# A change to a kernel

A Trainium2 kernel in raw Bass. Each change is traced through the code before it is run; then its result is given, and at the end why.

## The inputs

From the reference program:

~~~python
D_MODEL = 1024
BATCH = 1
SEQ = 256
DEPTH = 2
N_A = DEPTH // 2
N_B = DEPTH - N_A
LRU_WIDTH = D_MODEL
LRU_HEADS = 8
LRU_BLOCK = LRU_WIDTH // LRU_HEADS
LRU_CONV = 4
LRU_C = 8.0
N_HEADS = 8
HEAD_DIM = D_MODEL // N_HEADS
Q_BLOCK = 128
D_FF = 3 * D_MODEL
FFN_CONV = 3
DN_ALPHA = (2 * DEPTH) ** 0.25
DN_BETA = (8 * DEPTH) ** -0.25
LN_EPS = 1e-5
GRID_W = 64
CTX_LEN = 256
A_GROUPS = 4
A_GROUP_DIM = 128
A_WIDTH = A_GROUPS * A_GROUP_DIM
B_WIDTH = 512
CONV_WIDTH = 31
CONV_PAD = (CONV_WIDTH - 1) // 2
AB_IN = A_WIDTH + 2 * B_WIDTH
AB_MIX = A_WIDTH + B_WIDTH
C_HEADS = 4
C_KV_HEADS = 2
C_GROUP = C_HEADS // C_KV_HEADS
C_HEAD_DIM = 128
C_WIDTH = C_HEADS * C_HEAD_DIM
C_KV_WIDTH = C_KV_HEADS * C_HEAD_DIM
D_HEADS = 4
D_NOPE = 128
D_ROPE = 64
D_V = 128
Q_LORA = 384
KV_LORA = 256
D_WIDTH = D_HEADS * D_V
CD_IN = C_WIDTH + 2 * C_KV_WIDTH + Q_LORA + KV_LORA + D_ROPE
CD_MIX = C_WIDTH + D_WIDTH
ROPE_THETA = 10000.0
N_GROUPS = 4
EXPERTS_PER_GROUP = 8
TOP_K = 2
def setup_inputs(seed=0):
    out = dict(first_inputs(seed))
    for name, value in second_inputs(seed + 1).items():
        if name != "x":
            out[name + "_2"] = value
    return out
def setup_inputs(seed=0):
    import zlib
    import numpy as np
    out = dict(_drawn_inputs(seed))
    spreads = {}
    factors = {'lru_b_in': 3.617,
     'lru_conv_b': 4.266,
     'lru_b_gates': 8.0,
     'lru_b_out': 6.014,
     'ffn_conv_b': 6.565,
     'ctx_2': 3.014,
     'norm_mix_g_2': 3.889,
     'conv_b_2': 7.22,
     'conv_norm_g_2': 5.1,
     'q_norm_g_2': 8.0,
     'k_norm_g_2': 8.0,
     'cq_norm_g_2': 8.0,
     'ckv_norm_g_2': 8.0,
     'router_grp_b_2': 8.0,
     'router_exp_b_2': 5.64}
    for name, (base, spread) in spreads.items():
        noise = np.random.default_rng([zlib.crc32(name.encode()), seed]).standard_normal(out[name].shape)
        drawn = base * np.exp(spread * noise) if base else spread * noise
        out[name] = __import__('jax').numpy.asarray(drawn.astype(out[name].dtype))
    for name, factor in factors.items():
        out[name] = (out[name] * factor).astype(out[name].dtype)
    return out
~~~

## The kernel

This version passes the check below. Parts that the changes do not touch are left out, as marked.

~~~python
from contextlib import ExitStack
import numpy as np
import concourse.bass as bass
from concourse import mybir
ALU = mybir.AluOpType
ACT = mybir.ActivationFunctionType
AX = mybir.AxisListType
F32 = mybir.dt.float32
BF16 = mybir.dt.bfloat16
I32 = mybir.dt.int32
ds = bass.ds
P = 128
D = 1024
KT = D // P
S = 256
N2 = 2 * S
NH = 8
FF = 3 * D
CH = 512
# ... lines 20 to 22 left out
MSLOTS = 6
MOD_SLOT = 7
PAIRS = 7
# ... lines 26 to 29 left out
B = 64
NTOK = [2 * S, S]
NBLK = [2 * (((2 * n + NE * B) // B + 1) // 2) for n in NTOK]
# ... lines 33 to 35 left out
GRID_W = 64
MIXED = range(2, 2 * PAIRS)
N_MIX = len(MIXED)
WIDE = range(2 * PAIRS - 4, 2 * PAIRS)
N_WIDE = len(WIDE)
STATIC, HEAVY, LIGHT = 4, 96, 32
# ... lines 42 to 54 left out
TAB = {}
# ... lines 56 to 66 left out
    order, base, room = [], [], []
    for turn in range(NE // 2):
# ... lines 69 to 88 left out
    both = lambda a: a.reshape(2, P, S).transpose(1, 0, 2).reshape(P, 2 * S)
    put("cos_l", both(np.cos(ang)))
    put("sin_l", both(-np.sin(ang)))
    row, col = (l // GRID_W).astype(np.float32), (l % GRID_W).astype(np.float32)
# ... lines 93 to 106 left out
    put("iota", np.tile(p, (P, 1)).astype(np.float64))
# ... lines 108 to 113 left out
    order, base, room = places()
    put("order", np.concatenate([np.tile(order, (NE, 1)), order[:, None]], 1).astype(np.float64))
# ... lines 116 to 123 left out
        self.eng, self.sem, self.n, self.turn, self.per, self.start = eng, sem, 0, None, 0, 0
# ... lines 125 to 136 left out
        self.turn, self.per, self.start = turn, per, self.n
    def end_loop(self, turns=None):
        assert self.n - self.start == self.per, (self.n - self.start, self.per)
        self.turn = None
        if turns is not None:
            self.n = self.start + self.per * turns
def build(nc, a):
    ctx = ExitStack()
    with ctx:
        def sb(name, shape, dt=F32):
            return ctx.enter_context(nc.sbuf_tensor(name, shape, dt))
        def sem(name):
            return ctx.enter_context(nc.semaphore(name))
# ... lines 150 to 152 left out
        X = sb("X", [P, KT, N2])
        H, S3 = (ring[:, MSLOTS + j, :].rearrange("p (k n) -> p k n", k=KT) for j in range(2))
        S1 = sb("S1", [P, KT, N2])
        S2 = sb("S2", [P, KT, N2])
        vec = sb("vec", [P, NVEC])
        tab = sb("tab", [P, NTAB])
        std = sb("std", [P, 2, N2])
        modv = sb("modv", [P, 2, 48, 2])
# ... lines 161 to 165 left out
        rt = sb("rt", [P, 1024])
# ... lines 167 to 171 left out
        T = ctx.enter_context(nc.psum_tensor("T", [P, 8, 512], F32))
        def tabv(name, n, off=0, rows=P):
            return tab[0:rows, TAB[name] + off:TAB[name] + off + n]
        def vc(name, i=0, n=1):
            return vec[:, VEC[name] + i:VEC[name] + i + n]
        ident, ones = tabv("ident", P), tabv("ones", P)
        def flat(t):
            return t[:, :, :].rearrange("p a n -> p (a n)")
# ... lines 180 to 193 left out
        slot_of, nth, prev, _users = [], [], [], {}
# ... lines 195 to 228 left out
        u0, n_units = {}, 0
        for name, n in [("lru_x", 4), ("lru_y0", 1), ("gates", 8), ("lru_y1", 3), ("lru_out", 4),
                        ("att", 12 + 3 * NH), ("attn_out", 4), ("in_ab", 12), ("dft1", 8), ("dft2", 4), ("out_ab", 8),
                        ("rows_ctx", 4), ("lgT0", 1), ("logit0", 1), ("rows0", 4), ("rank0", 2), ("comb0", 8),
# ... lines 233 to 239 stand in the diff
            return T[:, u % 4, 0:n]
# ... lines 241 to 247 left out
        def read(eng, u):
            eng.wait_ge(free[u % 4], u // 4 + 1)
# ... lines 250 to 279 left out
        f_gate, mod_red = sem("f_gate"), sem("mod_red")
        at_ln, at_l, at_e, at_w0, at_w = sem("at_ln"), sem("at_l"), sem("at_e"), sem("at_w0"), sem("at_w")
        gs_ready = sem("gs_ready")
        c_sq, c_ms, c_std, c_nrm, c_ready = sem("c_sq"), sem("c_ms"), sem("c_std"), sem("c_nrm"), sem("c_ready")
        u_zero, x_gate, lg_ctx = sem("u_zero"), sem("x_gate"), sem("lg_ctx")
        n_sq, n_ms, n_std, n_nrm, h_ready = sem("n_sq"), sem("n_ms"), sem("n_std"), sem("n_nrm"), sem("h_ready")
        ln_rs, ln_bc, n_rs, n_bc = sem("ln_rs"), sem("ln_bc"), sem("n_rs"), sem("n_bc")
        yc_ready, yn_ready, yb_ready = sem("yc_ready"), sem("yn_ready"), sem("yb_ready")
        act_own, dve_own = sem("act_own"), sem("dve_own")
        s_out = sem("s_out")
# ... lines 290 to 296 stand in the diff
        so_a, so_m, so_e, so_n = sem("so_a"), sem("so_m"), sem("so_e"), sem("so_n")
        so_b, so_t, so_c, so_o = sem("so_b"), sem("so_t"), sem("so_c"), sem("so_o")
        spare_landed = sem("spare_landed")
        sc_done = (32 * PAIRS, 16 * (N_MIX + 1), 16 * (N_WIDE + 1))
# ... lines 301 to 306 stand in the diff
            return (n // 2, n % 2) if n < 8 else (4 + 2 * ((n - 8) // 4) + n % 2, (n - 8) // 2 % 2)
        def logits(l):
            return T[:, 4:4 + TT[l] // 2, :].rearrange("p b (t e) -> p (b t) e", t=2)[:, :, 0:36]
# ... lines 310 to 339 left out
        yb = part(S1, 3072, 2, 512)
        xgT, sg, hm, hT = part(S1, 0, 8, P), part(S1, 1024, 2, 256), part(S1, 1536, 2, 256), part(S1, 2048, 2, 256)
        onehot = part(S1, 2560, 4, P)
        gwT, y_last = part(S1, 0, 512), part(S1, 3072, D)
# ... lines 344 to 353 left out
        def spare(c):
            if c == 0:
                return X[:, :, S:N2]
            return tab[:, TAB["dft_d"]:TAB["dft_d"] + 2 * D].rearrange("p (k n) -> p k n", n=S)
# ... lines 358 to 363 stand in the diff
            def released(c):
# ... lines 365 to 376 left out
            def static(c):
                if prev[c] is not None:
                    released(prev[c])
                src = chunks[c]
                k, n = src.shape[1], src.shape[2]
                sp_.dma_start(slot(c, k, n), src).then_inc(w_landed[slot_of[c]], 16)
            def ffn(l):
# ... lines 384 to 388 left out
                def load(i, p, j):
                    src = (up[:, :, ds(i * (2 * CH) + p * CH, CH)], up[:, :, ds(i * (2 * CH) + (p * CH + FF), CH)],
# ... lines 391 to 482 left out
                def turn(i, at, sems_, first_down=0, parts=(False, False), refill=True, ahead=None, nth_part=None):
                    if refill:
                        gate_up_at(expert_of(i + 1, 0), at, sems_)
                    a0, b0 = expert_of(i, 0), expert_of(i, 1)
                    if nth_part is not None:
                        refill_in_parts(nth_part, b0, 3, (r["landed"][3], r["landed"][4]), 2 * i + 2)
                    else:
                        gate_up(i, b0)
                    if parts[0]:
                        down_rest(i, 0, a0)
                    elif first_down is not None:
                        down(i, 0, a0 if first_down == 0 else expert_of(i + 1, 0))
                    if ahead is not None:
                        refill_in_parts(ahead, expert_of(i + 2, 0), *((MSLOTS, odd) if ahead == 2 else (0, even)), 2 * i + 3)
                    if parts[1]:
                        down_rest(i, 1, b0)
                    else:
                        down(i, 1, b0)
# ... lines 501 to 556 left out
        def _(pe):
# ... lines 558 to 575 left out
            def quarter_sums(x, n, start, stop, bank_=7):
                for q in range(4):
                    ins = pe.matmul(T[32 * q:32 * q + 32, bank_, 0:n // 4], ones[:, 0:32], x[:, q * n // 4:(q + 1) * n // 4],
                                    start=start, stop=stop)
                return ins
# ... lines 581 to 585 left out
            def keep_busy(n, bank_=5):
                for _ in range(n):
                    pe.matmul(T[:, bank_, :], zb[:, 0:P], zb[:, :], start=True, stop=True)
# ... lines 589 to 609 left out
            def layer_norm(i):
# ... lines 611 to 617 left out
                if i % 2 == 0:
                    for b in range(4):
                        ins = pe.matmul(T[:, 4 + b, :], zb[:, 0:P], zb[:, :], start=True, stop=False,
                                        skip_group_check=True)
# ... lines 622 to 630 left out
            def ffn(l):
                base = c0[f"ffn{l}"]
                with pe.Fori(0, NJ // 2) as i:
                    for p in range(2):
# ... lines 635 to 669 left out
                        down(1)
# ... lines 671 to 687 stand in the diff
            def rows_turned(u, j, v):
# ... lines 689 to 694 left out
            def route(l):
# ... lines 696 to 712 left out
                for t in range(tt):
                    at = t // 2 * B
# ... lines 715 to 725 left out
                pe.matmul(bank(u)[:, 0:tt * NE], tabv("before", P), rt[:, 0:tt * NE], start=True, stop=False,
                          skip_group_check=True)
# ... lines 728 to 751 left out
            def experts(l):
                t0 = first_turn(pe, l)
# ... lines 754 to 761 stand in the diff
                            sort_rows(l)
                        for t in range(TT[l]):
                            ins = pe.matmul(T[:, 6 + k // 4, (k % 4) * P:(k % 4 + 1) * P],
                                            hrow[:, t, k * P:(k + 1) * P], onehot[:, t, :],
                                            start=(t == 0), stop=(t == TT[l] - 1))
                    ins.then_inc(r["tr"], 1)
                def up(i, s, at, sems_, nth_, done="m_full", in_parts=False, came=None):
                    for j in range(2):
                        pe.wait_ge(sems_[j], 16 * nth_)
                    if came is not None:
                        pe.wait_ge(early_came[came], 96 * (l + 1))
                    pe.wait_ge(r["xT"], 2 * i + (s + 2))
                    w = ring[:, at:at + 2, :]
                    for k in range(KT):
                        for c in range(2):
                            ins = pe.matmul(T[c * B:(c + 1) * B, s, :].rearrange("p (g n) -> p g n", g=2),
                                            xgT[:, k, s * B:(s + 1) * B],
                                            w[:, :, k * CH + c * 256:k * CH + (c + 1) * 256],
                                            start=(k == 0), stop=(k == KT - 1))
# ... lines 781 to 786 stand in the diff
                    row = (B, HEAVY)[j]
# ... lines 788 to 793 left out
                def down_small(i, j):
                    pe.wait_ge(r["landed"][3 * j + 2], 16 * i + 16)
                    pe.wait_ge(r["m_act"], 2 * i + 2)
# ... lines 797 to 811 left out
                def down(i, s, elsewhere=False, home=0, last=True):
# ... lines 813 to 822 left out
                    for f in range(MJ):
                        off = (f % 2) * P + (f // 2) * B
                        for n in range(2):
                            out = T[n * B:(n + 1) * B, 4 + s, :]
                            w = (part_home[l] if f < home else wd)[:, f, n * 512:(n + 1) * 512]
                            if elsewhere:
                                at = 4 * (f % 2) + 2 * n
                                out, w = out.rearrange("p (a n) -> p a n", a=2), spare(f // 2)[:, at:at + 2, :]
                            ins = pe.matmul(out, hT[:, s, off:off + B], w, start=(f == 0), stop=(f == MJ - 1))
                    if last:
                        ins.then_inc(r["y_full"], 1)
                for j in range(4):
                    read(pe, u0[f"rows{l}"] + j)
                even, odd, second = r["a_even"][2 * l:2 * l + 2], r["a_odd"][2 * l:2 * l + 2], (r["landed"][3], r["landed"][4])
                turn_tokens(t0, k_sort=(3, 6)[l])
                sort_tables(l)
                up(t0, 0, 0, even, 1, in_parts=True)
                pe.wait_ge(r["planned"], l + 1)
                ql = final_turn(pe, l, 0)
# ... lines 842 to 856 stand in the diff
                        up(i + 1, 0, at, sems_, nth_, in_parts=next_in_parts, came=came[1])
                    if not down_early:
# ... lines 859 to 913 stand in the diff
                        ins = pe.matmul(out[:, t * P:(t + 1) * P], g0[:, 2 * v + t, k * P:(k + 1) * P], ident,
                                        start=False, stop=False, skip_group_check=True)
                    return ins
                def from_last(v, k, out, start):
                    pe.wait_ge(r["y_last"], 3 * l + 2 + k // 4)
                    return pe.matmul(out, y_last[:, k * P:(k + 1) * P], gwT[:, v * S:(v + 1) * S],
                                     start=start, stop=False, skip_group_check=True)
                pe.wait_ge(r["gw_out"], l + 1)
# ... lines 922 to 1279 left out
                dense(c, 4, lambda k: kt8(oo, k), u0["out_cd"] + 2 * j, S)
# ... lines 1281 to 1288 stand in the diff
            A = nc.scalar.activation
# ... lines 1290 to 1294 left out
            def ln_root(i):
                act.wait_ge(ln_var, i + 1)
                A(std[:, 0, 0:S // 4], T[:, LN_VAR[i], 0:S // 4], ACT.Sqrt, scale=1.0 / D, bias=LN_EPS).then_inc(ln_std, 1)
# ... lines 1298 to 1305 left out
            def ffn(l):
                nc.scalar.preload_act_table(ACT.Gelu_apprx_tanh)
                with act.Fori(0, NJ // 2) as i:
                    for t, m in ((t, t % 4) for t in range(8)):
                        for h in range(2):
# ... lines 1311 to 1315 left out
                            A(hab[:, m % 2, h, :], T[:, 2 * (m % 2) + h, 0:S], ACT_F,
                              scale=vec[:, ds(i * 8 + (VEC["ffn_conv_w"] + cw), 1)],
# ... lines 1318 to 1325 stand in the diff
                      ACT.Square).then_inc(n_sq, 1)
            def norm_root(r, k_tiles=KT, n=N2):
                act.wait_ge(n_ms, r + 1)
                A(std[:, 0, 0:n // 4], T[:, 7, 0:n // 4], ACT.Sqrt, scale=1.0 / (k_tiles * P), bias=RMS_EPS).then_inc(n_std, 1)
            def norm_shift(shift, n=N2, out=H, v0=0):
                l, w, q = shift
                for k in range(KT):
                    act.wait_ge(n_nrm, 8 * q + k + 1)
                    for v in range(v0, v0 + n // S):
# ... lines 1335 to 1343 stand in the diff
                if shift is not None:
                    norm_shift(shift, n)
# ... lines 1346 to 1349 left out
            def route(l):
# ... lines 1351 to 1358 left out
                A(rt[:, 992:992 + 5 * tt], rt[:, 992:992 + 5 * tt], ACT.Exp).then_inc(r["gx"], 1)
            def experts(l):
                nc.scalar.preload_act_table(ACT.Silu)
                act.wait_ge(r["planned"], l + 1)
                t0 = first_turn(act, l)
# ... lines 1364 to 1373 stand in the diff
                def gate_a(i, q):
                    act.wait_ge(r["a_up"], q + (N_WIDE * l + 1 - WIDE.start))
                    A(sg[:, 0, :], T[:, 0, 0:256], ACT.Silu).then_inc(r["sg_a"], 1)
                def gate_small(i, j):
                    act.wait_ge(r["m_full"], 2 * i + (j + 3))
                    A(sg[:, 1, j * P:(j + 1) * P], T[:, 1, 256 * j:256 * j + P], ACT.Silu).then_inc(r["sg"], 1)
# ... lines 1380 to 1385 stand in the diff
                        act.wait_ge(r["y_sc"][s], 16 + sc_done[s] * l)
                    act.wait_ge(r["y_full"], 2 * i + (s + 3))
                    A(yb[:, s, :], T[:, 4 + s, :], ACT.Copy).then_inc(r["m_act"], 1)
                    handed(i, s)
                def hand_over_mixed(q, s, wide):
                    i = t0 + q
                    if s == 0:
                        act.wait_ge(r["y_sc"][0], 16 * q + sc_done[0] * l)
                        if wide:
                            act.wait_ge(r["y_sc"][2], 16 * q + (sc_done[2] * l + 16 - 16 * WIDE.start))
# ... lines 1396 to 1406 left out
                def store(q, s):
# ... lines 1408 to 1414 left out
                    at = nc.s_assert_within(q, 2 * PAIRS, NBLK[l] // 2 - 1, skip_runtime_bounds_check_because=
# ... lines 1416 to 1419 left out
                def gate_next(q, wide_next):
                    if wide_next:
                        gate_a(t0 + q + 1, q + 1)
                        gate_small(t0 + q + 1, 0)
                    else:
                        gate(t0 + q + 1, 0)
                def turn(q):
                    gate(t0 + q, 1)
                    hand_over(q, 0)
                    gate_next(q, False)
                    hand_over(q, 1)
                def mixed_turn(q, wide, wide_next):
                    gate_small(t0 + q, 1)
# ... lines 1433 to 1438 stand in the diff
                with act.Fori(2, WIDE.start - 1) as q:
                    mixed_turn(q, False, False)
                mixed_turn(WIDE.start - 1, False, True)
                with act.Fori(WIDE.start, WIDE.stop - 1) as q:
# ... lines 1443 to 1463 left out
                act.sem_inc(r["m_act"], 2)
# ... lines 1465 to 1637 left out
                    heads_out(n - 1)
# ... lines 1639 to 1646 stand in the diff
            V = nc.vector
            STT = V.scalar_tensor_tensor
            def layer_norm(i):
# ... lines 1650 to 1654 left out
                V.reciprocal(std[:, 1, 0:S // 4], std[:, 0, 0:S // 4]).then_inc(ln_rs, 1)
# ... lines 1656 to 1798 left out
            def norm(r, gain, n=N2, out=H):
                norm_rs(r, n)
                norm_scale(r, gain, n, out)
# ... lines 1802 to 1820 left out
                    V.tensor_scalar(oh, tabv("iota", P), rel[:, t:t + 1], None, ALU.is_equal)\
# ... lines 1822 to 1835 left out
                    dve.sem_inc(r["xT"], 1)
# ... lines 1837 to 1893 left out
                V.tensor_scalar(eq, tabv("order", NE, 0, NE), rcol, None, ALU.is_equal)
                V.tensor_copy(rt[:, 544:544 + n], bank(u, n)).then_inc(free[u % 4], 1)
                dve.wait_ge(r["rank_row"], l + 1)
                V.tensor_scalar(eq_t, T[0:NE, 3, 0:NE], tabv("order", 1, NE, NE), None, ALU.is_equal).then_inc(r["eqs"], 1)
# ... lines 1898 to 1956 left out
            def rows_of_blocks():
                to, m = rt[:, 544:544 + 4 * PAIRS + 2 * N_MIX], 4 * PAIRS
                held = rt[:, NE:2 * NE]
                own.mark(V.tensor_scalar(to[:, 0:m], held[:, 0:m], tabv("row_at", 1), float(2 ** 20), ALU.is_le, ALU.mult))
                for j in range(2):
                    n1 = own.mark(V.tensor_scalar(
                        to[:, m + j * N_MIX:m + (j + 1) * N_MIX],
                        held[:, 4:m].rearrange("p (q s) -> p s q", s=2)[:, j, :], tabv("row_at", 1, 1 + j), float(2 ** 20),
                        ALU.is_le, ALU.mult))
                own.wait(n1)
                own(V.tensor_tensor(to, to, tabv("home", m + 2 * N_MIX), ALU.add))
                V.tensor_copy(rows_to, to).then_inc(r["y_to"], 1)
# ... lines 1969 to 1980 left out
            def experts(l):
                t0 = first_turn(dve, l)
                ql = final_turn(dve, l, 0)
                tl = t0 + ql
                def gated(i, s):
                    dve.wait_ge(r["sg"], 2 * i + (s + 1))
                    paired = lambda v: v.rearrange("p (q a) -> p a q", a=2)
                    V.tensor_tensor(hm[:, s, :].rearrange("p (a q) -> p a q", a=2), paired(sg[:, s, :]),
                                    paired(T[:, s, 256:512]), ALU.mult).then_inc(r["hm"], 1)
                def hidden(i, s):
                    dve.wait_ge(r["hT_full"], 2 * i + (s + 1))
                    V.tensor_copy(hT[:, s, :], T[:, 2, 0:256]).then_inc(r["hT"], 1)
                tt, nx = TT[l], (NBLK[l] - NE) // 2
                def rows_in_y():
                    late, bound = rt[:, 968:968 + nx], rt[:, 976:977]
                    own(V.tensor_scalar(late, tab[:, TAB["iota"]:TAB["iota"] + nx], 2.0, rt[:, 816 + NE - 1:816 + NE],
                                        ALU.mult, ALU.is_lt))
                    own(V.tensor_reduce(bound, late, AX.X, ALU.add))
                    own(V.tensor_scalar(bound, bound, float(P), float(P * (NE // 2 - 1)), ALU.mult, ALU.add))
                    for k in range(2):
                        at, kept, moved = rt[:, 688 + 4 * k:688 + 4 * k + tt], rt[:, 980:980 + tt], rt[:, 984:984 + tt]
                        own(V.tensor_scalar(kept, at, bound, None, ALU.is_ge))
                        own(V.tensor_scalar(moved, at, -1.0, float(NO_ROW), ALU.mult, ALU.add))
                        own(V.tensor_tensor(moved, moved, kept, ALU.mult))
                        own(V.tensor_tensor(moved, moved, at, ALU.add))
                        V.tensor_copy(dst[:, 0:tt, k], moved).then_inc(r["dest"], 1)
                        dve.wait_ge(r["dest"], 2 * l + k + 1)
                def next_rows(i):
                    V.tensor_scalar(rel, rel, -float(P), None, ALU.add).then_inc(r["oh_own"], 1)
                    dve.wait_ge(r["oh_own"], i * 5 + (5 - l))
                    rows(l, i, 5 - l)
                def gated_small(i, j):
# ... lines 2013 to 2039 stand in the diff
                    V.tensor_tensor(hm[:, 0, :].rearrange("p (a q) -> p a q", a=2), paired(sg[:, 0, :]),
                                    paired(T[:, 0, 256:512]), ALU.mult)
                    gated_small(i, 0)
                def mixed_turn(q, wide):
                    i = t0 + q
                    next_rows(i)
                    if wide:
                        gated_wide(i, q)
                        dve.wait_ge(r["hT_full"], 2 * i + 1)
                        V.tensor_copy(flat(hT)[:, 0:3 * P], T[:, 2, 0:3 * P]).then_inc(r["hT"], 1)
                    else:
# ... lines 2051 to 2068 stand in the diff
                                        ALU.is_equal, ALU.mult))
                    own(V.tensor_scalar(other, tabv("iota", P), rel[:, 4 + t:5 + t], rt[:, 744 + t:745 + t],
                                        ALU.is_equal, ALU.mult))
                    ins = V.tensor_tensor(onehot[:, t, :], onehot[:, t, :], other, ALU.add)
                ins.then_inc(r["gw"], 1)
                gated(tl, 1)
                hidden(tl, 1)
            def combine(l):
# ... lines 2077 to 2372 left out
                ins.then_inc(free[u % 4], 1)
# ... lines 2374 to 2380 stand in the diff
            pool.wait_ge(s_tab, 16)
            for dst_, src in (
                (X[:, :, S:N2], a["ctxT"].rearrange("(k p) n -> p k n", p=P)),
# ... lines 2384 to 2386 left out
            ):
                pool.dma_start(dst_, src).then_inc(s_late, 16)
            pool.wait_ge(x_ready, 24)
            pool.memset(flat(S2)[:, 0:4 * 2 * (S + 2 * PADC)], 0.0).then_inc(u_zero, 1)
# ... lines 2391 to 2401 left out
            def moe(l):
# ... lines 2403 to 2427 left out
                for t in range(tt):
                    for k in range(2):
                        pool.indirect_dma_start((g0, g1)[k][:, t, :], None, y_rows,
# ... lines 2431 to 2437 stand in the diff
    import concourse.bacc as _bacc
# ... lines 2439 to 2441 left out
    def tiles(v):
# ... lines 2443 to 2468 left out
~~~

## The check

Each version is built for the chip and then run in the instruction-level simulator with its race detector on. The run must end, and the outputs must be finite and agree with the reference within bounds. A version can fail by a data race, a semaphore race, a deadlock, NaN or inf, wrong values, a read of memory that it has not written, or a refusal by the build. The simulator fills memory that was never written with NaN and refuses most reads of bytes that still belong to an earlier tile.

## Change 1, to the kernel above

~~~diff
--- before.py
+++ after.py
@@ -233,7 +233,7 @@
                         ("in_cd", 6), ("ss_qk", 4), ("in_cd2", 3), ("rope_c", 3), ("in_cd3", 2), ("ss", 2), ("uq", 3),
                         ("ukv_k", 4), ("rope_d", 3), ("ukv_v", 4),
                         ("out_cd", 4),
-                        ("lgT1", 1), ("logit1", 1), ("rows1", 4), ("rank1", 2), ("comb1", 4)]:
+                        ("lgT1", 1), ("logit1", 1), ("rows1", 4), ("rank1", 2)]:
             u0[name] = n_units
             n_units += n
         def bank(u, n=2 * S):
@@ -290,7 +290,7 @@
         r = {k: sem(k) for k in (
             "ge", "gx", "m_ready", "dest", "planned", "listed", "zeroed", "m_full", "sg", "hm", "hT_full", "hT", "xT", "tr",
             "y_full", "m_act", "oh", "a_up", "sg_a", "ranked", "rank_row", "eqs", "sorted", "oh_own", "y_to", "y_all", "cb", "gw", "gw_full", "gw_out", "y_last")}
-        for k, n in (("a_even", 4), ("a_odd", 4), ("y_out", 2), ("y_sc", 3), ("y_st", 4), ("cg", 4)):
+        for k, n in (("a_even", 4), ("a_odd", 4), ("y_out", 1), ("y_sc", 3), ("y_st", 2), ("cg", 4)):
             r[k] = sems(k, n)
         r["landed"] = {m: sem(f"landed{m}") for m in range(2, MSLOTS)}
         cd_sq, cd_qk, cd_n, cd_rot = sem("cd_sq"), sem("cd_qk"), sem("cd_n"), sem("cd_rot")
@@ -301,6 +301,9 @@
         LATE, LATE_N = max(NBLK) + 2, max(NBLK) // 2 - 2 * PAIRS
         early_read, early_came = sem("early_read"), sems("early_came", 5)
         part_landed = sems("part_landed", 2)
+        cmb_full, cmb_free, gw_own = sem("cmb_full"), sem("cmb_free"), sem("gw_own")
+        PLAIN, NARROW, BROAD = range(3)
+        gws = flat(std).rearrange("p (a n) -> p a n", a=4)
         block = ctx.enter_context(nc.Block())
         N_CONST, N_LATE = 1, 5
         def head(n):
@@ -358,6 +361,7 @@
         part_home = (tabv("cos_l", D).rearrange("p (f n) -> p f n", f=1), part(S2, 2048, 2, D))
         TT = [NTOK[l] // P for l in range(2)]
         nsq0 = [0, 4, 6, 10, 14, 18, 22]
+        LAST_ADDED = (0, 2, 1, 3)
         ACT_F = ACT.Identity
         @block.sync
         def _(sp_):
@@ -671,17 +675,18 @@
                         up(3)
                         down(2)
                         down(3)
-            def norm_sums(r, k_tiles=KT, n=N2, sq=S1, off=0):
+            def norm_sums(r, k_tiles=KT, n=N2, sq=S1, off=0, pairs=None):
+                order = [2 * j + i for j in pairs or range(k_tiles // 2) for i in range(2)]
                 for k in range(k_tiles):
                     if k % 2 == 0:
                         pe.wait_ge(n_sq, nsq0[r] + k // 2 + 1)
-                    ins = quarter_sums(sq[:, off + k, 0:n], n, k == 0, k == k_tiles - 1)
+                    ins = quarter_sums(sq[:, off + order[k], 0:n], n, k == 0, k == k_tiles - 1)
                 ins.then_inc(n_ms, 1)
             def norm_spread(r, n=N2):
                 pe.wait_ge(n_rs, r + 1)
                 spread(n).then_inc(n_bc, 1)
-            def norm(r, k_tiles=KT, n=N2, sq=S1, off=0):
-                norm_sums(r, k_tiles, n, sq, off)
+            def norm(r, k_tiles=KT, n=N2, sq=S1, off=0, pairs=None):
+                norm_sums(r, k_tiles, n, sq, off, pairs)
                 keep_busy(6)
                 norm_spread(r, n)
                 keep_busy(6)
@@ -754,8 +759,10 @@
                 if l == 0:
                     pe.sem_inc(r["m_full"], 2)
                     pe.sem_inc(r["y_full"], 2)
-                def turn_tokens(i, k_sort=None):
+                def turn_tokens(i, k_sort=None, added=None):
                     pe.wait_ge(r["xT"], 2 * i + 1)
+                    if added is not None:
+                        pe.wait_ge(cmb_free, added)
                     pe.wait_ge(r["oh"], i + 1)
                     for k in range(KT):
                         if k == k_sort:
@@ -781,6 +788,39 @@
                         if in_parts and k in (1, 3, 5):
                             ins.then_inc(early_read, 1)
                     ins.then_inc(r[done], 1)
+                def rows_weights(q, i, prev):
+                    pe.wait_ge(r["gw"], q + 1)
+                    pe.wait_ge(r["m_act"], 2 * i + 2)
+                    homes = ((T[:, 3, 0:S], 0, B), (T[:, 3, S:N2], B, B)) if prev == PLAIN else \
+                        ((T[:, 3, 0:S], 0, B), (T[:, 3, S:N2], HEAVY, 32), (T[:, 5, 0:S], B, 32))
+                    for out, row, n in homes[0:3 if prev == BROAD else 2]:
+                        for t in range(2):
+                            for c in range(0, P, n):
+                                ins = pe.matmul(out[c:c + n, t * P:(t + 1) * P], onehot[:, 2 + t, row:row + n], ident,
+                                                start=True, stop=True)
+                    ins.then_inc(r["gw_full"], 1)
+                def rows_added(q, i, prev, e_round):
+                    if e_round == 0:
+                        pe.wait_ge(r["gw_out"], q + 1)
+                    else:
+                        pe.wait_ge(r["xT"], 2 * i + 5)
+                    at = 4 + 2 * e_round
+                    for e in range(2):
+                        c = 2 * e_round + e
+                        for h in range(2 if prev == PLAIN else 1):
+                            for n in range(2):
+                                ins = pe.matmul(T[:, at + n, e * S:(e + 1) * S], yb[n * B:(n + 1) * B, h, c * P:(c + 1) * P],
+                                                gws[n * B:(n + 1) * B, h, :], start=(e == 0 and h == 0),
+                                                stop=(prev == PLAIN and h == 1), skip_group_check=True)
+                    for h in ((), (1,), (1, 0))[prev]:
+                        for e in range(2):
+                            for n in range(2):
+                                f = 32 * (2 * n + e_round)
+                                ins = pe.matmul(T[:, at + n, e * S:(e + 1) * S],
+                                                yb[f:f + 32, 1, h * S + e * P:h * S + (e + 1) * P],
+                                                gws[f:f + 32, 2 - h, :], start=False,
+                                                stop=(h == 2 - prev), skip_group_check=True)
+                    ins.then_inc(cmb_full, 1)
                 def up_small(i, j, at):
                     pe.wait_ge(r["xT"], 2 * i + 3)
                     w = ring[:, at:at + 2, :].rearrange("p g (k c q a) -> p g k c a q", k=KT, c=2, a=2)
@@ -842,15 +882,24 @@
                 tl = t0 + ql
                 in_front = (2 * PAIRS + 1) * l
                 def turn(i, at, sems_, nth_, at1, sems1, nth1, elsewhere=False, homes=(0, 0), late=False, first=False,
-                         down_early=False, came=(None, None), next_in_parts=False):
+                         down_early=False, came=(None, None), next_in_parts=False, q=None, prev=None):
                     turn_hidden(i, 0)
                     if first:
                         up(i, 1, at1, sems1, nth1, in_parts=True)
-                    turn_tokens(i + 1)
+                    if prev is None:
+                        turn_tokens(i + 1, added=2 * q + 2 if l == 1 and late else None)
+                    else:
+                        turn_tokens(i + 1, added=None if first or down_early else 2 * q)
+                        rows_weights(q, i, prev)
+                        rows_added(q, i, prev, 0)
                     if not first:
                         up(i, 1, at1, sems1, nth1, in_parts=not late, came=came[0])
+                    if prev is not None:
+                        pe.wait_ge(cmb_free, 2 * q + 1)
                     down(i, 0, elsewhere, homes[0])
                     turn_hidden(i, 1)
+                    if prev is not None:
+                        rows_added(q, i, prev, 1)
                     if down_early:
                         down(i, 1, home=homes[1])
                     if not late:
@@ -859,55 +908,99 @@
                         down(i, 1, home=homes[1])
                     if late:
                         up(i + 1, 0, at, sems_, nth_)
-                def mixed_turn(i, at, sems_, nth_, nth1, wide=True, wide_next=True, came=None):
+                def mixed_turn(i, at, sems_, nth_, nth1, wide=True, wide_next=True, came=None, q=None, prev=None):
                     pe.wait_ge(r["hm"], 2 * i + 1)
                     for j in range(2):
                         ins = pe.transpose(T[:, 2, j * P:(j + 1) * P], hm[:, 0, j * P:(j + 1) * P], ident)
                     if wide:
                         ins = hidden_small(0)
                     ins.then_inc(r["hT_full"], 1)
-                    turn_tokens(i + 1)
+                    if prev is None:
+                        turn_tokens(i + 1)
+                    else:
+                        turn_tokens(i + 1, added=2 * q)
+                        rows_weights(q, i, prev)
+                        rows_added(q, i, prev, 0)
                     for j in range(2):
                         pe.wait_ge(second[j], 16 * nth1)
                     if not wide:
                         pe.wait_ge(early_came[3], 96 * (l + 1))
                     up_small(i, 1, 3)
+                    if prev is not None:
+                        pe.wait_ge(cmb_free, 2 * q + 1)
                     down(i, 0, last=not wide)
                     if wide:
                         down_small(i, 0)
                     pe.wait_ge(r["hm"], 2 * i + 2)
                     hidden_small(1).then_inc(r["hT_full"], 1)
+                    if prev is not None:
+                        rows_added(q, i, prev, 1)
                     if wide_next:
                         up(i + 1, 0, at, sems_, nth_, done="a_up")
                         up_small(i + 1, 0, at)
                     else:
                         up(i + 1, 0, at, sems_, nth_, came=came)
                     down_small(i, 1)
-                def mixed_pair(q, wide, wide_next):
-                    mixed_turn(t0 + 2 * q, MSLOTS, odd, q + 1, 2 * q + (in_front + 1), wide, wide,
-                               None if wide else 2)
-                    mixed_turn(t0 + 2 * q + 1, 0, even, q + 2, 2 * q + (in_front + 2), wide, wide_next,
-                               None if wide else 4)
+                def mixed_pair(q, wide, wide_next, prev):
+                    own_kind = BROAD if wide else NARROW
+                    for j in range(2):
+                        mixed_turn(t0 + (2 * q + j), (MSLOTS, 0)[j], (odd, even)[j], q + (1 + j), 2 * q + (in_front + 1 + j),
+                                   wide, wide_next if j else wide, None if wide else (2, 4)[j],
+                                   q=2 * q + j, prev=None if l == 0 else (prev, own_kind)[j])
+                def added_at_end(q, kind):
+                    rows_weights(q + 1, t0 + q + 1, kind)
+                    for e_round in range(2):
+                        rows_added(q + 1, t0 + q, kind, e_round)
+                if l == 1:
+                    pe.sem_inc(cmb_full, 2)
                 turn(t0, MSLOTS, odd, 1, 3, second, in_front + 1, first=True, next_in_parts=True)
                 turn(t0 + 1, 0, even, 2, 3, second, in_front + 2, elsewhere=(l == 1), homes=((1, 0), (0, 2))[l],
-                     down_early=(l == 1), came=(1, 0), next_in_parts=True)
-                with pe.Fori(1, WIDE.start // 2 - 1) as q:
-                    mixed_pair(q, False, False)
-                mixed_pair(WIDE.start // 2 - 1, False, True)
+                     down_early=(l == 1), came=(1, 0), next_in_parts=True, q=1, prev=(None, PLAIN)[l])
+                if l == 1:
+                    mixed_pair(1, False, False, PLAIN)
+                with pe.Fori(1 + l, WIDE.start // 2 - 1) as q:
+                    mixed_pair(q, False, False, NARROW)
+                mixed_pair(WIDE.start // 2 - 1, False, True, NARROW)
                 for q in range(WIDE.start // 2, PAIRS):
-                    mixed_pair(q, True, q < PAIRS - 1)
+                    mixed_pair(q, True, q < PAIRS - 1, BROAD if q > WIDE.start // 2 else NARROW)
+                if l == 1:
+                    added_at_end(2 * PAIRS - 1, BROAD)
                 with pe.Fori(2 * PAIRS, ql) as q:
-                    turn(t0 + q, 0, even, q - (PAIRS - 2), MSLOTS, odd, q - (PAIRS - 1), late=True)
+                    turn(t0 + q, 0, even, q - (PAIRS - 2), MSLOTS, odd, q - (PAIRS - 1), late=True, q=q)
+                    if l == 1:
+                        added_at_end(q, PLAIN)
                 keep_busy(4, 3)
                 turn_hidden(tl, 0)
+                keep_busy(8 * l, 3)
                 up(tl, 1, 3, second, in_front + 2 * PAIRS + 1)
-                pe.wait_ge(r["gw"], l + 1)
-                for t in range(TT[l]):
-                    ins = pe.transpose(T[:, 3, t * P:(t + 1) * P], onehot[:, t, :], ident)
-                ins.then_inc(r["gw_full"], 1)
+                if l == 0:
+                    pe.wait_ge(r["gw"], l + 1)
+                    for t in range(TT[l]):
+                        ins = pe.transpose(T[:, 3, t * P:(t + 1) * P], onehot[:, t, :], ident)
+                    ins.then_inc(r["gw_full"], 1)
+                else:
+                    rows_weights(ql + 1, tl, PLAIN)
+                    pe.wait_ge(cmb_free, 2 * ql + 2)
                 turn_hidden(tl, 1)
                 down(tl, 0)
                 down(tl, 1)
+                if l == 0:
+                    return
+                pe.wait_ge(r["gw_out"], ql + 2)
+                pe.wait_ge(r["m_act"], 2 * tl + 3)
+                for h in range(2):
+                    for e_round in range(2):
+                        if h == 1:
+                            pe.wait_ge(r["y_last"], 4 + e_round)
+                        at = (6, 0)[e_round]
+                        for e in range(2):
+                            c = 2 * e_round + e
+                            for n in range(2):
+                                ins = pe.matmul(T[:, at + n, e * S:(e + 1) * S], yb[n * B:(n + 1) * B, h, c * P:(c + 1) * P],
+                                                gws[n * B:(n + 1) * B, 2 + h, :], start=(e == 0 and h == 0), stop=(h == 1),
+                                                skip_group_check=True)
+                        if h == 1:
+                            ins.then_inc(cmb_full, 1)
             def combine(l):
                 def gathered(v, k, out):
                     for t in range(2):
@@ -1281,8 +1374,7 @@
             norm(5, n=S)
             route(1)
             experts(1)
-            combine(1)
-            norm(6, n=S, sq=S2)
+            norm(6, n=S, sq=S2, pairs=LAST_ADDED)
         @block.scalar
         def _(act):
             own = Chain(act, act_own)
@@ -1318,8 +1410,8 @@
                               bias=vec[:, ds(i * 8 + (VEC["ffn_conv_b"] + cb), 1)]).then_inc(f_id, 1)
                         act.wait_ge(f_gate, i * 8 + (24 * l + t + 1))
                         A(hab[:, m % 2, 0, :], hab[:, m % 2, 0, :], ACT.Gelu_apprx_tanh).then_inc(f_gelu, 1)
-            def norm_squares(r, src, k_tiles=KT, n=N2, sq=S1, off=0, wait=None):
-                for j in range(k_tiles // 2):
+            def norm_squares(r, src, k_tiles=KT, n=N2, sq=S1, off=0, wait=None, pairs=None):
+                for j in pairs or range(k_tiles // 2):
                     if wait is not None:
                         wait(2 * j + 1)
                     A(sq[:, off + 2 * j:off + 2 * j + 2, 0:n], src[:, 2 * j:2 * j + 2, 0:n],
@@ -1335,9 +1427,9 @@
                         ins = A(out[:, k, v * S:(v + 1) * S], out[:, k, v * S:(v + 1) * S], ACT_F,
                                 bias=modv[:, l, 24 * w + k, v:v + 1])
                     ins.then_inc(h_ready, 1)
-            def norm(r, src, k_tiles=KT, n=N2, sq=S1, off=0, wait=None, shift=None, table=None):
+            def norm(r, src, k_tiles=KT, n=N2, sq=S1, off=0, wait=None, shift=None, table=None, pairs=None):
                 nc.scalar.preload_act_table(ACT.Sqrt)
-                norm_squares(r, src, k_tiles, n, sq, off, wait)
+                norm_squares(r, src, k_tiles, n, sq, off, wait, pairs)
                 norm_root(r, k_tiles, n)
                 if table is not None:
                     nc.scalar.preload_act_table(table)
@@ -1364,10 +1456,11 @@
                 ql = final_turn(act, l, 0)
                 tl = t0 + ql
                 if l == 0:
-                    for s in range(4):
+                    for s in range(2):
                         act.sem_inc(r["y_st"][s], 32 * (2 * PAIRS + 1))
                     act.sem_inc(r["m_act"], 2)
-                act.wait_ge(r["zeroed"], 16 * 5)
+                if l == 0:
+                    act.wait_ge(r["zeroed"], 16 * 5)
                 def gate(i, s):
                     act.wait_ge(r["m_full"], 2 * i + (s + 3))
                     A(sg[:, s, :], T[:, s, 0:256], ACT.Silu).then_inc(r["sg"], 1)
@@ -1380,6 +1473,66 @@
                 def handed(i, s):
                     act.wait_ge(r["m_act"], 2 * i + (s + 3))
                     act.sem_inc(r["y_out"][l], 1)
+                def kept(q, s):
+                    i = t0 + q
+                    act.wait_ge(r["y_full"], 2 * i + (s + 3))
+                    A(yb[:, s, :], T[:, 4 + s, :], ACT.Copy).then_inc(r["m_act"], 1)
+                def kept_mixed(q, s, wide):
+                    act.wait_ge(r["y_full"], 2 * (t0 + q) + (s + 3))
+                    if s == 0:
+                        ins = A(yb[:, 0, :], T[:, 4, :], ACT.Copy)
+                    if s == 1 or wide:
+                        ins = A(yb[:, 1, s * 256:(s + 1) * 256], T[:, 5 - 2 * s, 0:256], ACT.Copy)
+                    ins.then_inc(r["m_act"], 1)
+                def row_weights(q, prev, at=0):
+                    act.wait_ge(r["gw_full"], q + 1)
+                    ins = A(gws[:, at:at + 2, :], T[:, 3, :].rearrange("p (a n) -> p a n", a=2), ACT.Copy)
+                    if prev == BROAD:
+                        ins = A(gws[:, 2, :], T[:, 5, 0:S], ACT.Copy)
+                    ins.then_inc(r["gw_out"], 1)
+                def late_turn_kept(q):
+                    gate(t0 + q, 1)
+                    act.wait_ge(cmb_full, 2 * q + 2)
+                    kept(q, 0)
+                    kept(q, 1)
+                    gate(t0 + q + 1, 0)
+                    row_weights(q + 1, PLAIN)
+                def mixed_turn_kept(q, wide, wide_next, prev):
+                    row_weights(q, prev)
+                    gate_small(t0 + q, 1)
+                    act.wait_ge(cmb_full, 2 * q + 2)
+                    kept_mixed(q, 0, wide)
+                    gate_next(q, wide_next)
+                    kept_mixed(q, 1, wide)
+                def phase_kept():
+                    gate(t0, 0)
+                    gate(t0, 1)
+                    kept(0, 0)
+                    gate(t0 + 1, 0)
+                    kept(0, 1)
+                    row_weights(1, PLAIN)
+                    gate(t0 + 1, 1)
+                    act.wait_ge(cmb_full, 4)
+                    kept(1, 0)
+                    gate(t0 + 2, 0)
+                    kept(1, 1)
+                    with act.Fori(2, WIDE.start - 1) as q:
+                        mixed_turn_kept(q, False, False, NARROW)
+                    mixed_turn_kept(WIDE.start - 1, False, True, NARROW)
+                    mixed_turn_kept(WIDE.start, True, True, NARROW)
+                    with act.Fori(WIDE.start + 1, WIDE.stop - 1) as q:
+                        mixed_turn_kept(q, True, True, BROAD)
+                    mixed_turn_kept(WIDE.stop - 1, True, False, BROAD)
+                    row_weights(2 * PAIRS, BROAD)
+                    with act.Fori(2 * PAIRS, ql) as q:
+                        late_turn_kept(q)
+                    gate(tl, 1)
+                    row_weights(ql + 1, PLAIN, at=2)
+                    kept(ql, 0)
+                    act.wait_ge(r["y_full"], 2 * tl + 4)
+                    for j in range(2):
+                        A(yb[:, 1, j * S:(j + 1) * S], T[:, 5, j * S:(j + 1) * S], ACT.Copy).then_inc(r["y_last"], 1)
+                    return ql
                 def hand_over(q, s):
                     i = t0 + q
                     if q:
@@ -1433,6 +1586,8 @@
                     hand_over_mixed(q, 0, wide)
                     gate_next(q, wide_next)
                     hand_over_mixed(q, 1, wide)
+                if l == 1:
+                    return phase_kept()
                 gate(t0, 0)
                 turn(0)
                 turn(1)
@@ -1639,8 +1794,8 @@
             heads_out(15)
             norm(5, X, n=S, wait=lambda k: read(act, u0["out_cd"] + k // 2), shift=(1, 1, 4), table=ACT.Exp)
             route(1)
-            experts(1)
-            norm(6, X, n=S, sq=S2, wait=lambda k: read(act, u0["comb1"] + k // 2))
+            ql = experts(1)
+            norm(6, X, n=S, sq=S2, wait=lambda k: act.wait_ge(cmb_free, 2 * ql + 3 + LAST_ADDED.index(k // 2)), pairs=LAST_ADDED)
         @block.vector
         def _(dve):
             own = Chain(dve, dve_own)
@@ -2013,27 +2168,67 @@
                     dve.wait_ge(r["sg"], 2 * i + (j + 1))
                     V.tensor_tensor(hm[:, 1, j * P:(j + 1) * P], sg[:, 1, j * P:(j + 1) * P],
                                     T[:, 1, 256 * j + P:256 * (j + 1)], ALU.mult).then_inc(r["hm"], 1)
-                def plain_turn(i):
+                relw = rt[:, 688:696]
+                def row_weights(q):
+                    others = (rt[:, 256:384], rt[:, 384:512])
+                    if not (isinstance(q, int) and q == 0):
+                        dve.wait_ge(gw_own, 5 * q)
+                    for t in range(tt):
+                        V.tensor_scalar(onehot[:, 2 + t, :], tabv("iota", P), relw[:, t:t + 1], rt[:, 740 + t:741 + t],
+                                        ALU.is_equal, ALU.mult).then_inc(gw_own, 1)
+                        V.tensor_scalar(others[t], tabv("iota", P), relw[:, 4 + t:5 + t], rt[:, 744 + t:745 + t],
+                                        ALU.is_equal, ALU.mult).then_inc(gw_own, 1)
+                    dve.wait_ge(gw_own, 5 * q + 4)
+                    for t in range(tt):
+                        ins = V.tensor_tensor(onehot[:, 2 + t, :], onehot[:, 2 + t, :], others[t], ALU.add)
+                    ins.then_inc(r["gw"], 1)
+                    V.tensor_scalar(relw, relw, -float(P), None, ALU.add).then_inc(gw_own, 1)
+                def add_rows(full_at, banks, tiles, parts=False):
+                    dve.wait_ge(cmb_full, full_at)
+                    for n in range(2):
+                        for e in range(2):
+                            k = tiles[n] + e
+                            ins = STT(out=X[:, k, 0:S], in0=T[:, banks + n, e * S:(e + 1) * S],
+                                      scalar=modv[:, 1, 40 + k, 0:1], in1=X[:, k, 0:S], op0=ALU.mult, op1=ALU.add)
+                        if parts or n == 1:
+                            ins.then_inc(cmb_free, 1)
+                def add_round(q, e_round):
+                    add_rows(2 * q + (1 + e_round), 4 + 2 * e_round, (2 * e_round, 4 + 2 * e_round))
+                def plain_turn(i, q, late=False):
                     next_rows(i)
                     gated(i, 0)
+                    if l == 1 and late:
+                        add_round(q, 0)
+                        add_round(q, 1)
                     hidden(i, 0)
                     tokens(i + 1, 0)
+                    if l == 1 and not late:
+                        add_round(q, 0)
                     gated(i, 1)
                     tokens(i + 1, 1)
                     hidden(i, 1)
+                    if l == 1 and not late:
+                        add_round(q, 1)
+                    if l == 1:
+                        row_weights(q)
                 gated(t0, 0)
                 hidden(t0, 0)
                 places_of_tokens(l)
                 own(V.tensor_copy(rt[:, 688:696], rel))
                 next_rows(t0)
                 gated(t0, 1)
-                rows_of_blocks()
+                if l == 0:
+                    rows_of_blocks()
                 tokens(t0 + 1, 0)
                 tokens(t0 + 1, 1)
                 hidden(t0, 1)
                 token_weights(l)
-                rows_in_y()
-                plain_turn(t0 + 1)
+                if l == 0:
+                    rows_in_y()
+                else:
+                    row_weights(0)
+                    dve.sem_inc(cmb_free, 2)
+                plain_turn(t0 + 1, 1)
                 def gated_wide(i, q):
                     dve.wait_ge(r["sg_a"], q + (N_WIDE * l + 1 - WIDE.start))
                     paired = lambda v: v.rearrange("p (q a) -> p a q", a=2)
@@ -2051,18 +2246,33 @@
                         gated(i, 0)
                         hidden(i, 0)
                     tokens(i + 1, 0)
+                    if l == 1:
+                        add_round(q, 0)
                     gated_small(i, 1)
                     tokens(i + 1, 1)
                     dve.wait_ge(r["hT_full"], 2 * i + 2)
                     V.tensor_copy(hT[:, 1, P:2 * P], T[:, 2, 3 * P:4 * P]).then_inc(r["hT"], 1)
+                    if l == 1:
+                        add_round(q, 1)
+                        row_weights(q)
                 with dve.Fori(2, WIDE.start) as q:
                     mixed_turn(q, False)
                 with dve.Fori(WIDE.start, WIDE.stop) as q:
                     mixed_turn(q, True)
                 with dve.Fori(2 * PAIRS, ql) as q:
-                    plain_turn(t0 + q)
+                    plain_turn(t0 + q, q, late=True)
                 gated(tl, 0)
+                if l == 1:
+                    add_round(ql, 0)
+                    add_round(ql, 1)
                 hidden(tl, 0)
+                if l == 1:
+                    row_weights(ql)
+                    gated(tl, 1)
+                    hidden(tl, 1)
+                    for e_round in range(2):
+                        add_rows(2 * ql + (3 + e_round), (6, 0)[e_round], (2 * e_round, 4 + 2 * e_round), parts=True)
+                    return
                 other = rt[:, 384:384 + P]
                 for t in range(tt):
                     own(V.tensor_scalar(onehot[:, t, :], tabv("iota", P), rel[:, t:t + 1], rt[:, 740 + t:741 + t],
@@ -2374,7 +2584,6 @@
             norm(5, lambda k, v: gsv[:, 3, k, v:v + 1], n=S)
             route(1)
             experts(1)
-            combine(1)
             norm(6, lambda k, v: vc("final_g", k), n=S)
         @block.gpsimd
         def _(pool):
@@ -2431,7 +2640,6 @@
                                                 bass.IndirectOffsetOnAxis(ap=dst[:, t, k:k + 1], axis=0))\
                             .then_inc(r["cg"][t], 16)
             moe(0)
-            moe(1)
             pool.wait_ge(s_out, 32)
 def kernel(**inputs):
     import numpy as _np
~~~

### Trace

1. The diff, in order.
- The `comb1` units go, so the last unit is `rank1`.
- `y_out` shrinks to 1 semaphore and `y_st` to 2.
- New: `cmb_full`, `cmb_free`, `gw_own`, and `gws` as four 256-wide views of `std`; `LAST_ADDED=(0,2,1,3)`.
- PE: `norm_sums` takes a pair order; `turn_tokens` may wait on `cmb_free`. New `rows_weights` (banks 3 and 5) and `rows_added` (banks 4,5 then 6,7). `turn`, `mixed_turn` and the end of `experts` call them; the final sums go to banks 6,7 and 0,1. `combine(1)` goes.
- ACT: `phase_kept` replaces the stores of layer 1. It writes `yb` and `gws`, and norm 6 waits on `cmb_free`.
- DVE: `row_weights`, `add_rows` into `X[:, k, 0:S]`, and no `rows_in_y` in layer 1.
- Pool: `moe(1)` goes.

2. Counts of `gw`, `gw_full`, `gw_out`. Layer 0 leaves `gw` and `gw_full` at 1, and `combine` waited for `gw_out` at `l + 1`. DVE `row_weights(0)` makes `gw` 2. PE turn q=1 waits `q + 1` = 2, makes `gw_full` 2, ACT waits 2 and makes `gw_out` 2, and `rows_added` waits 2. At q=14, `added_at_end(13, BROAD)` waits `gw` 15, after DVE `row_weights(13)`. These agree.

3. Counts of `cmb_full`, `cmb_free`. Both start at 2. Turn 1: PE gives 3 and 4; `add_round(1, e)` waits `2 * q + (1 + e_round)` = 3, 4 and frees 3, 4. Mixed turn 2 waits `added` = 4. After q=14 both are 30, which `turn_tokens` of late turn 14 wants (2·14+2). After `ql` both are 2ql+2; the final rounds bring `cmb_full` to 2ql+3 and 2ql+4, as `add_rows` waits. With `parts=True` `cmb_free` goes up four times, to 2ql+6.

4. Do the engines block each other in turn 1? PE: tokens, `rows_weights(1)` (needs `kept(0, 1)`), `rows_added` 0, `up(i,1)`, wait 3, `down(i,0)`. ACT: `kept(0, 1)`, `row_weights(1)`, `gate(t0+1,1)`, wait 4. DVE: `tokens(i+1,0)`, `add_round(1,0)`, `gated(i,1)`, `tokens(i+1,1)`, `hidden(i,1)`. `up(i,1)` comes before the wait for 3, and `tokens(i+1,1)` comes before the `xT` wait of round 1 needs it. No cycle. A middle mixed turn has the same order: `down_small` of the previous turn precedes the `m_act` wait. In a late turn the sums are added before `hidden(i, 0)`, and PE produced them in the previous `added_at_end`. No cycle there either.

5. Layouts. NARROW: small rows lie in `yb[f:f+32, 1, S...]` with f = 32(2n+e_round), which means columns 256(2n+e_round)+128e, i.e. tile k = 4n+2·e_round+e; `add_rows` uses `tiles[n] + e`, the same k. Weights for row 96 are replicated on four quadrants. BROAD adds `gws[2]` from bank 5 for row 64. Pair 5 gets NARROW then BROAD, and ACT calls q=10 with NARROW and 11 to 13 with BROAD. They match.

6. Accumulation flags. `start` only for e=0, h=0 clears the bank's bits, so e=1's first matmul overwrites, as the Trainium skill's PSUM page says of clear bits. K=64 row tiles at 0 and 64 go to banks `at` and `at+1`, so different 64-row tiles do not share a bank. The narrow pieces at rows 0/32 or 64/96 stay within the half that already writes that bank.

7. Reuse of `yb`, `gws`, `onehot`. In turn 1, the mixed turns and the late turns ACT waits `cmb_full` 2q+2 before `kept(q, 0)`, after PE has read the old `yb` and `gws`; before `kept(ql, 0)` it waits for `gw_full` ql+2, which PE raises behind those reads. `onehot[:, 2 + t]` is rewritten at the end of turn q, after `add_round(q)` saw sums issued behind `rows_weights(q)`. `relw` is guarded by `gw_own` 5q and 5q+4. Whether `token_weights` ends with a wait before `row_weights(0)` reads column 740 is in omitted lines. `y_last`: layer 0 waits up to 3, layer 1 adds 4 and 5, and PE waits 4 and 5.

8. Banks 6,7 at the change to late turns. `rows_added(14, ..., 1)` overwrites what `add_round(13,1)` reads. Is it ordered? PE waited `gw` 15, whose increment comes on DVE behind that add. DVE is strict FIFO by the TensorE page, with a drain between operations. Closed.

9. Final rounds. Round 0 is put in `at = (6, 0)[e_round]`, so n=0 in bank 6 and n=1 in bank 7. DVE runs `add_rows(2ql+3, 6, (0, 4), parts=True)`:
- n=0: reads bank 6, updates k=0,1, then `cmb_free` becomes 2ql+3;
- n=1: reads `T[:, 7, 0:256]` for k=4 and `T[:, 7, 256:512]` for k=5, then 2ql+4.
Round 1 then reads banks 0 and 1, for k=2,3 and 6,7.

10. Norm 6 against those reads. ACT `norm_squares(6)` begins with j=0 and waits `2 * ql + 3 + LAST_ADDED.index(0)` = 2ql+3. This is met as soon as k=0,1 are done. It squares tiles 0,1 and increments `n_sq` to nsq0[6]+1 = 23. PE `norm_sums(6)` at k=0 waits `n_sq` ≥ 23 and calls `quarter_sums(..., n=S, start)`, whose default is `bank_=7`: it writes `T[32q:32q+32, 7, 0:64]`. Is the read of bank 7 for k=4 ordered before this write?

11. The chain into the PE write is DVE k=1 → `cmb_free` 2ql+3 → ACT square → `n_sq` 23. DVE's k=4 and k=5 reads come after the increment of 2ql+3. The later PE waits do not help: `y_last` 5 concerns ACT, and `cmb_free` 2ql+2 is older. The wait for 2ql+4 stands only in ACT before pair j=2, whose square raises `n_sq` to 24, which PE asks for only at its third tile. By then its first two tiles were written to bank 7. So nothing orders the write with the reads.

12. Timing makes it close as well. Two PSUM-source DVE operations of 256 elements take by the table about (120+256)/0.96 ≈ 390 ns each, some 780 ns after the increment. One ACT operation of 512 elements takes about 186+427 ≈ 613 ns. PE can enter bank 7 while k=5 is read. The PSUM page calls two engines in one bank and quadrant a collision even at disjoint columns; columns 0:64 also overlap k=4's range outright.

13. Other checks of norm 6. The pair order matches on ACT and PE. `S2` is overwritten only after the final PE sums. `std[:, 0, 0:64]` is written after `n_ms`, behind the last `gws` reads.

14. Counts, layouts and waits up to the last turn close on the printed lines. The fault is in the tail: releasing pair 0 early lets PE restart bank 7 while DVE still reads round 0's second half from it. It exists on every schedule as a missing order. Remaining doubt lies in omitted helpers and in whether the detector judges by order or by observed overlap. The forecast is a data race on PSUM bank 7.

Verdict before the run: it fails with a data race (chance of passing: 14 in 100).

### Result

The version failed with a data race.

~~~text
PsumBankConflict: PSUM bank conflict (core 0): PE WRITE(T) and the earlier DVE READ(T) both use PSUM bank 7, partitions 0-31, and nothing orders them: the earlier instruction is DVE instruction #2067 and engine PE is only synchronized with DVE instructions through #2065.
Prior Instruction I-14639 : DVE TensorScalarPtr out=[dt.float32@X_set+2560:[[4096, 128], [1, 256]]] in=[dt.float32@T_set+3840:[[4096, 128], [1, 256]], dt.float32@modv_set+186:[[192, 128], [1, 1]], dt.float32@X_set+2560:[[4096, 128], [1, 256]]] op0=AluOpType.mult reverse0=False op1=AluOpType.add reverse1=False apply_transpose=False is_tensor_scalar_addr=False is_scalar_tensor_tensor=True is_tensor_tensor_scan=False negate_second_output=False  update:S[cmb_free]++1
Current Instruction I-9003 :  PE Matmult wait:S[n_sq]>=23 out=[dt.float32@T_set+3584:[[4096, 32], [1, 64]]] in=[dt.float32@S2_set:[[4096, 128], [1, 64]], dt.float32@tab_set+384:[[3875, 128], [1, 32]]] start_tensor_calc=True stop_tensor_calc=False tile_size=(128, 32) tile_position=(0, 0) 
~~~

## Trying a fix

Steps 10 and 11 found it: `n_sq` 23 orders PE only behind DVE #2065. DVE #2067, I-14639, is the k=5 read at `T_set+3840`; I-9003 writes bank 7 at `T_set+3584`. PE itself must wait for `cmb_free` at `2 * ql + 4`, keeping ACT's early squares.

~~~diff
--- before.py
+++ after.py
@@ -1002,4 +1002,5 @@
                         if h == 1:
                             ins.then_inc(cmb_full, 1)
+                pe.wait_ge(cmb_free, 2 * ql + 4)
             def combine(l):
                 def gathered(v, k, out):
~~~

The k=5 operation carries the increment to `2 * ql + 4`, so both bank 7 reads precede norm 6's first sum. DVE needs only `cmb_full` at `2 * ql + 3` for it, which PE has already given, so no cycle arises. Later `cmb_free` increments come from DVE behind the counted ones. Banks 0 and 1 are untouched by the sums, and the spread follows all squares. What remains is a fault in omitted norm helpers or wrong values, neither seen yet. Chance of passing: 85 in 100.

The patched version passed the check.

The pass confirms that PE's own wait for `cmb_free` at `2 * ql + 4` closes the bank 7 hazard and adds neither a deadlock nor a further failure in the simulator; the patched version was not run on a chip. The patch cures the fault. It gives up the overlap of PE's sum over pair 0 with DVE's additions for tiles 4 and 5, while ACT still squares pair 0 early. The try says that PE itself must wait, which is too strong: a wait in ACT for `cmb_free` at `2 * ql + 4` before its first square would order PE through `n_sq` as well, but would delay that square.

## Why change 1 failed

The deciding rule, from the Trainium skill's PSUM page and the message, is that two engines must not use one bank and quadrant unordered. By that page a chip that overlaps them raises `PSUM_COLLISION` and may misread; this was not run.

Before the change, norm 6 waited for the units of `comb1`, which lie in banks 0 to 3 through `u % 4`. A sum that began after the first of them therefore entered bank 7, where none of the combination's results remained to be read.

The trace in hindsight. Steps 9 to 11 decided it: early release of pair 0, `bank_=7` as default, and bank 7 still to be read for tiles 4 and 5. The message names tile 5, the read that step 12 expected PE to meet.

One remark in step 13 is too strong: ACT squares pair 0 into `S2` after `cmb_free` 2ql+3, which follows only round 0's sums, so round 1's sums need not be finished. This does no harm, because those sums read `yb` and `gws`, not `S2`.

The result settles the doubt about the detector: it objects to missing order. The pass of the patched version also supports the counts and layouts of steps 2 to 8 in the simulator. Step 7 left the end of `token_weights` open because its lines are left out.

To carry over. When a consumer is released part by part, list every bank that the releasing engine has yet to read after the first increment, and compare the list with every bank that the released work writes, directly or through another engine, a helper's default bank included. Where they share a bank and a quadrant, the write needs an order behind the read.
